# A change to a kernel

A Trainium2 kernel in raw Bass. Each change is traced through the code before it is run; then its result is given, and at the end why.

## The inputs

From the reference program:

~~~python
D_MODEL = 1024
BATCH = 1
SEQ = 256
DEPTH = 1
DEC_BATCH = 8
DEC_SEQ = 1
PAST_LEN = 256
PAGE_SIZE = 128
H_A = 4
DK_A = 128
DV_A = 128
W_A = H_A * DV_A
HGRN_CHUNK = 64
H_B = 4
DK_B = 64
DV_B = 2 * DK_B
QK_B = H_B * 2 * DK_B
W_B = H_B * DV_B
Q_BLOCK = 128
NEG_INF = -1e30
N_EXPERTS = 32
TOP_K = 4
D_FF = D_MODEL
SWIGLU_LIMIT = 7.0
SWIGLU_ALPHA = 1.702
MOE_BLOCK = 128
EPS = 1e-6
IN_SPLITS = (W_A, 2 * W_A, 3 * W_A, 4 * W_A, 4 * W_A + QK_B, 4 * W_A + 2 * QK_B,
             4 * W_A + 2 * QK_B + W_B, 4 * W_A + 2 * QK_B + W_B + D_MODEL)
D_IN = 4 * W_A + 2 * QK_B + W_B + 2 * D_MODEL
kernel_name = 'hgrn2_diffattn_moe_decoder_step'
~~~

The reference program's inputs, by name, type and shape:

~~~text
x_prompt: float32 [1, 256, 1024]
x_sample: float32 [8, 1, 1024]
cache_k: float32 [1, 20, 128, 4, 128]
cache_v: float32 [1, 20, 128, 4, 128]
state_hgrn: float32 [1, 8, 4, 128, 128]
page_table: int32 [8, 2]
c_prompt: float32 [1, 1024]
c_sample: float32 [8, 1024]
w_mod: float32 [1, 1024, 6144]
b_mod: float32 [1, 6144]
g_pre_mix: float32 [1, 1024]
g_post_mix: float32 [1, 1024]
g_pre_ffn: float32 [1, 1024]
g_post_ffn: float32 [1, 1024]
w_in: float32 [1, 1024, 5632]
hgrn_lb: float32 [2, 512]
g_hgrn: float32 [1, 4, 128]
lam_q1: float32 [1, 64]
lam_k1: float32 [1, 64]
lam_q2: float32 [1, 64]
lam_k2: float32 [1, 64]
g_subln: float32 [1, 128]
w_proj_a: float32 [1, 512, 1024]
w_proj_b: float32 [1, 512, 1024]
w_out: float32 [1, 1024, 1024]
w_router: float32 [1, 1024, 32]
b_router: float32 [1, 32]
w_gate_up: float32 [1, 32, 1024, 2048]
b_gate_up: float32 [1, 32, 2048]
w_down: float32 [1, 32, 1024, 1024]
b_down: float32 [1, 32, 1024]
~~~

## The kernel

This version passes the check below. Parts that the changes do not touch are left out, as marked.

~~~python
import math
from contextlib import ExitStack
import numpy as np
import concourse.bass as bass
from concourse import mybir
F32 = mybir.dt.float32
BF16 = mybir.dt.bfloat16
I32 = mybir.dt.int32
U32 = mybir.dt.uint32
ALU = mybir.AluOpType
ACT = mybir.ActivationFunctionType
AX = mybir.AxisListType.X
P = 128
D = 1024
KC = D // P
TP = 256
NS = 8
T = TP + NS
NCH = 3
# ... lines 20 to 22 left out
CHUNK = 64
NHC = TP // CHUNK
# ... lines 25 to 27 left out
E = 32
TOPK = 4
M = 32
MAXB = E + T * TOPK // M + 1
# ... lines 32 to 100 left out
AUX_ORDER = ["vt"] + [f"xt{k}" for k in range(KC)] + ["mt0"] + """
# ... lines 102 to 106 left out
CHUNKS = [2, 0, 1]
AUX = {n: i for i, n in enumerate(AUX_ORDER)}
# ... lines 109 to 111 left out
def build(nc, a, o):
    ctx = ExitStack()
    with ctx:
# ... lines 115 to 117 left out
        def S(name):
            if name not in sems:
                sems[name] = ctx.enter_context(nc.semaphore(name))
            return sems[name]
        big = sb("big", [P, (NSLOT - 1) * UNIT])
# ... lines 123 to 151 left out
        biases = sb("biases", [96, 2 * D], BF16)
        sel = sb("sel", [96, E], BF16)
        zeros = sb("zeros", [96, P], BF16)
# ... lines 155 to 159 left out
        tab = sb("tab", [1, E + 1], I32)
# ... lines 161 to 165 left out
        PB = [ctx.enter_context(nc.psum_tensor(f"PB{i}", [P, 512], F32)) for i in range(8)]
        def C(name, rows=P):
            at, w = CONST[name]
            return cst[0:rows, at:at + w]
        ident = C("ident")
# ... lines 171 to 174 left out
        AQ, FG, LN, GC, KK, KD, ET, OA, OB = (
# ... lines 176 to 196 left out
        xn = wide[:, :].rearrange("p (c d) -> p c d", c=NCH)
# ... lines 198 to 239 left out
        def sv(n, lo=0, hi=None, rows=P, r0=0):
            s, w = sm[n]
            return small[r0:rows, s + lo:s + (w if hi is None else hi)]
        mo = {}
# ... lines 244 to 257 left out
        mask = cst[:, dead + 896:dead + 992].rearrange("p (c e) -> p c e", c=NCH)
# ... lines 259 to 263 left out
        mo["Pg"] = cst[:, dead + 512:dead + 608]
        square = modf[:, 0:D]
        ysq = modf[:, 0:512]
        ffn_scale = [(0, D, gates[:, 0:D])]
        ffn_shift = [(0, 512, tok[:, :]), (512, D, gpost[:, :])]
        ffn_scale_s = [(0, 768, attf[0:NS, :]), (768, D, C("sbias", NS)[:, 0:256])]
        ffn_shift_s = [(0, 512, modf[0:NS, 1024:1536]), (512, D, gpre[0:NS, :])]
        x1r = big[:, 3 * UNIT:3 * UNIT + NCH * D].rearrange("p (c d) -> p c d", c=NCH)
        g2r = big[:, 4 * UNIT:4 * UNIT + 2 * D].rearrange("p (s d) -> p s d", s=2)
        outr = big[:, 5 * UNIT:5 * UNIT + NCH * D].rearrange("p (c d) -> p c d", c=NCH)
        acc_of = {(0, 0): PB[0], (0, 1): PB[1], (1, 0): PB[2], (1, 1): PB[3]}
        GU = PB[4]
        DN, MISC, ACC2 = (PB[5 + ((AUX["pos"] + 1) + i) % 3] for i in range(3))
        def acc(c, half):
            return acc_of[c, half][:, :]
# ... lines 279 to 286 left out
        def aux(name):
            return PB[5 + (AUX[name] + 1) % 3]
        rows_of = [P, P, NS]
# ... lines 290 to 303 left out
        def _(sp):
            wmod = a["w_mod"][0].rearrange("(k p) n -> p k n", p=P)
            win = a["w_in"][0].rearrange("(k p) n -> p k n", p=P)
            def load_pa():
                w = a["w_proj_a"][0].rearrange("(h p) n -> p h n", p=P)
                sp.wait_ge(S("self_ready"), 1)
                sp.wait_ge(S("pd_ready"), H)
                sp.dma_start(pa_tile[0], w[:, :, 0:512]).then_inc(S("pa0_landed"), 16)
                sp.wait_ge(S("ms_ready"), 1)
                sp.dma_start(pa_tile[1], w[:, :, 512:1024]).then_inc(S("pa1_landed"), 16)
            for dst, src in ((vrows[VC:VC + 8, :], a["c_prompt"].rearrange("a (k p) -> (a k) p", p=P)),
                             (vrows[VC + 8:VC + 72, :], a["c_sample"].rearrange("a (k p) -> (a k) p", p=P)),
                             (ident, a["consts"][:, 0:P])):
                sp.dma_start(dst, src).then_inc(S("small_loaded"), 16)
            sp.dma_start(x[:, 0:2, :], a["x_prompt"][0].rearrange("(c p) d -> p c d", p=P)).then_inc(S("x_loaded"), 16)
            for n, u in enumerate(UNITS):
                if n >= 4:
                    sem, value = after_unit(n - 4)
                    sp.wait_ge(S(sem), value)
# ... lines 323 to 337 left out
                sp.dma_start(dst, src).then_inc(S(f"piece{n % 4}_landed"), 16)
            def load_unit(n):
# ... lines 340 to 344 left out
                sp.dma_start(unit_slot(n), src).then_inc(unit_landed(n)[0], 16)
            sp.wait_ge(S("merge_full"), 2 * KC)
            sp.wait_ge(S("st_stored"), 16)
            for h in range(2):
                sp.wait_ge(S(f"s0_{h}_stored"), 32)
            for n in range(4):
                load_unit(n)
            sp.wait_ge(S("merge_free"), 2 * KC)
            load_unit(7)
            sp.wait_ge(S("out_stored"), 32)
            load_unit(8)
            sp.wait_ge(S("yo_full"), 4)
# ... lines 357 to 362 stand in the diff
            sp.wait_ge(S("aux_full"), AUX["rt1"] + 1)
            load_unit(9)
            sp.wait_ge(S("tab_ready"), 1)
            for n in range(NSLOT, NLOAD):
                e, u = (n - NSLOT) // NU, (n - NSLOT) % NU
                if n == NSLOT or u == 0:
                    before = sp.value_load(used_tab[0:1, e:e + 1], min_val=0, max_val=NU * MAXB)
                sp.wait_ge(S("w_used"), before + (u + 1))
                load_unit(n)
            before = sp.value_load(used_tab[0:1, E - 2:E - 1], min_val=0, max_val=NU * MAXB)
            sp.wait_ge(S("w_used"), before + NU)
            sp.dma_start(x1r[:, 0:2, :], x_spill[0:TP, :].rearrange("(c p) d -> p c d", p=P)).then_inc(S("x1_back"), 16)
            sp.dma_start(g2r[:, 0, :], bass.AP(g_rows.tensor, 9 * D, [[0, P], [1, D]])).then_inc(S("g2_loaded"), 16)
            for j in range(4):
                cols = slice(j * 256, (j + 1) * 256)
                sp.dma_start(x1r[32 * j:32 * j + NS, 2, 0:256], x_spill[TP:T, cols]).then_inc(S("x1_back"), 16)
                sp.dma_start(g2r[32 * j:32 * j + NS, 1, 0:256], g_rows[1, 1:9, cols]).then_inc(S("g2_loaded"), 16)
            for j in range(2):
                sp.wait_ge(S("final_ready"), 2)
                sp.dma_start(o[1][:, 0, j * 256:(j + 1) * 256], outr[32 * j:32 * j + NS, 2, 0:256]
                             ).then_inc(S("samples_stored"), 16)
            sp.wait_ge(S("samples_stored"), 64)
        @block.gpsimd
        def _(pool):
# ... lines 387 to 445 left out
            for which, (g, first) in enumerate(((1, 0), (2, 2), (1, 2), (2, 0))):
                for i in range(2):
                    j = first + i
# ... lines 449 to 455 left out
            pool.memset(xn[:, 2, :], 0.0).then_inc(S("zeroed"), 1)
            for which, parts in ((3, ffn_scale_s), (2, ffn_shift_s)):
                for lo, hi, dst in parts:
                    pool.dma_start(dst, g_rows[which, 1:9, lo:hi]).then_inc(S("ffn_loaded"), 16)
            for lo, hi, dst in ffn_shift:
                pool.dma_start(dst, bass.AP(g_rows.tensor, 2 * 9 * D + lo, [[0, P], [1, hi - lo]])
                               ).then_inc(S("ffn_loaded"), 16)
            pool.wait_ge(S("merge_free"), 2 * KC)
# ... lines 464 to 480 stand in the diff
                    pool.dma_start(b_down[half][32 * j:32 * j + 32, :], a["b_down"][0, :, half * 512:(half + 1) * 512]
                                   ).then_inc(S("bdown_loaded"), 16)
            pool.wait_ge(S("x1_back"), 80)
            pool.wait_ge(S("scaled"), 1)
            pool.tensor_tensor(outr[:, 0, :], outr[:, 0, :], x1r[:, 0, :], ALU.add).then_inc(S("first_ready"), 1)
        @block.tensor
        def _(pe):
            def begin(name):
                if AUX[name] >= 3:
                    pe.wait_ge(S("aux_free"), AUX[name] - 2)
                return aux(name)
            def full(mm):
                mm.then_inc(S("aux_full"), 1)
# ... lines 494 to 497 left out
            def tr(out, in_, n=P):
                return pe.transpose(out, in_, ident[0:n, 0:n])
            pe.wait_ge(S("small_loaded"), 16 * 8)
            full(tr(begin("vt")[:, 0:NV], vrows[0:NV, :], NV))
# ... lines 502 to 513 left out
            def mods_after(u, half):
                for _ in range(MODS_AFTER[2 * IN_ORDER.index(u) + half]):
                    mod_part(*mods.pop(0))
            def mod_cols(name, g):
# ... lines 518 to 521 left out
                full(mm)
# ... lines 523 to 542 left out
            def in_tok(u, *between):
                names = IN_NAMES[u]
                banks = [proj_bank(n) for n in names]
                for half in range(2):
                    w = unit("in", u, half)
                    for c in range(2):
                        for k in range(KC):
                            mm = pe.matmul(banks[c][:, half * 256:(half + 1) * 256], hT[:, k, c * P:(c + 1) * P],
                                           w[:, k * 256:(k + 1) * 256], start=(k == 0), stop=(k == KC - 1))
                        if half:
                            mm.then_inc(S("proj_full"), 1)
                        for step in between[3 * half + c]:
                            step[0](*step[1:])
                    for k in range(KC):
                        j = k % 4
                        mm = pe.matmul(banks[2][32 * j:32 * j + 32, half * 256:(half + 1) * 256], hT[:, k, T - 32:T],
                                       w[:, k * 256:(k + 1) * 256], start=(k < 4), stop=(k >= 4))
                    mm.then_inc(S("proj_full" if half else "tok_half"), 1)
                    mods_after(u, half)
                    for step in between[3 * half + 2]:
                        step[0](*step[1:])
            def x_T(k):
                bank = begin(f"xt{k}")
                pe.wait_ge(S("xn_ready"), 1)
                for c in range(NCH):
                    n = rows_of[c]
                    mm = tr(bank[:, c * P:c * P + n], xn[0:n, c, k * P:(k + 1) * P], n)
                full(mm)
# ... lines 571 to 621 left out
            def value_rows(name):
                bank = begin(name)
                pe.wait_ge(S("cst_loaded"), 16)
# ... lines 625 to 637 left out
            def outer(h):
                banks = [begin(f"ou{h}{b}") for b in range(2)]
                pe.wait_ge(S("aux_free"), AUX["kks"] + 1)
# ... lines 641 to 667 left out
            def out_b(h):
                bank = begin(f"ob{h}")
                pe.wait_ge(S("aux_free"), AUX[f"pt{h}"] + 1)
# ... lines 671 to 675 left out
            def sample_scores():
                bank = begin("ss")
                pe.wait_ge(S("cst_loaded"), 16)
# ... lines 679 to 699 left out
            def sample_outputs():
                bank = begin("sv")
                pe.wait_ge(S("vals_ready"), 1)
                for h in range(H):
                    mm = pe.matmul(bank[:, h * NS:(h + 1) * NS], vals[:, h * P:(h + 1) * P],
                                   C("onehot_e")[:, h:E:H], start=True, stop=True)
                full(mm)
            def state_outputs():
                bank = begin("so")
                pe.wait_ge(S("vals_ready"), 2)
                for h in range(H):
                    mm = pe.matmul(bank[:, h * NS:(h + 1) * NS], vals[:, h * P:(h + 1) * P],
                                   C("onehot_e")[:, 0:NS], start=True, stop=True)
                full(mm)
            def head_sums(branch, sq):
                for i in range(3):
                    bank = begin(f"n{branch}{i}")
                    pe.wait_ge(S(f"sq{branch}_ready"), 1)
                    full(pe.matmul(bank[:, 0:352], C("ones"), sq[:, i * 352:(i + 1) * 352], start=True, stop=True))
            def logit_consts():
                bank = begin("lc")
                pe.wait_ge(S("wr_loaded"), 32)
                pe.wait_ge(S("aux_free"), AUX["mt1"] + 1)
# ... lines 723 to 727 left out
                full(mm)
# ... lines 729 to 755 left out
            def branch(name, src, first):
                for s in range(KC):
                    if first + s == 2:
# ... lines 759 to 764 left out
                    i = first + s
# ... lines 766 to 791 left out
            def x1_T(c, first, *names):
                n = rows_of[c]
                for i, name in enumerate(names):
                    bank = begin(name)
                    pe.wait_ge(S("x1_half"), first + (2 if c == 2 else i + 1))
                    for q in range(KC // len(names)):
# ... lines 798 to 807 stand in the diff
                        pe.wait_ge(S("x1T0_copied"), k // 4 + 1)
                    else:
                        pe.wait_ge(S("x1T1_ready" if k < 4 else "x1T1_copied"), 1)
                    mm = pe.matmul(bank[0:n, 0:E], hT[:, k, c * P:c * P + n], (wr if c == 2 else wrA)[:, k, :],
                                   start=(k == 0), stop=(k == KC - 1))
                full(mm)
            out_rows(0, 0).then_inc(S("yo_full"), 1)
            pe.wait_ge(S("yt_ready"), 2)
            for i in range(2):
                full(pe.matmul(begin(f"ys{i}")[0:NS, :], samples_of, ytile[:, i * 512:(i + 1) * 512],
                               start=True, stop=True))
            out_rows(0, 1).then_inc(S("yo_full"), 1)
            x1_T(2, 0, "xs")
            out_rows(1, 0).then_inc(S("yo_full"), 1)
            x1_T(0, 2, "xa0", "xa1")
# ... lines 823 to 842 stand in the diff
                for c in range(2):
                    for half in range(2):
                        for j in range(4):
                            rows = slice(32 * j, 32 * j + 32)
                            pe.matmul(acc(c, half)[rows, :], gate_T[rows, c * E:(c + 1) * E], b_down[half][rows, :],
# ... lines 848 to 854 left out
            def gather():
                for c in range(NCH):
                    for j in range(4):
                        by_row = xn[:, c, :].rearrange("t (u g i r) -> t g u r i", u=4, g=4, r=2)[:, j]
                        mm = pe.matmul(MISC[32 * j:32 * j + 32, 0:256], mo["Pm"][:, c * M:(c + 1) * M],
                                       by_row, start=(c == 0), stop=(c == NCH - 1))
                mm.then_inc(S("gathered"), 1)
            def scatter_prompt(last, chunks=(0, 1)):
                for c in chunks:
                    for half in range(2):
                        mm = pe.matmul(acc(c, half), mo["PgT"][64 * half:64 * half + 64, c * P:(c + 1) * P],
                                       mo["y"][64 * half:64 * half + 64, :], start=False, stop=last,
                                       tile_position=(64 * half, 0))
                return mm
            def scatter_samples(last):
                for j in range(4):
                    rows = slice(64 * (j // 2), 64 * (j // 2) + 64)
                    mm = pe.matmul(ACC2[32 * j:32 * j + NS, 0:256], mo["PgT"][rows, TP:T],
                                   mo["y"][rows, (j % 2) * 256:(j % 2 + 1) * 256], start=False, stop=last,
                                   tile_position=(64 * (j // 2), 32 * j))
                mm.then_inc(S("scattered"), 1)
            def gates_T():
                for c in range(NCH):
                    n = rows_of[c]
                    for j in range(4):
# ... lines 880 to 896 stand in the diff
                first = pe.value_load(tab[0:1, e:e + 1], min_val=0, max_val=MAXB)
                last = pe.value_load(tab[0:1, e + 1:e + 2], min_val=1, max_val=MAXB)
                with pe.Fori(first, last) as b:
                    pe.wait_ge(S("xT_ready"), b + 1)
                    pe.wait_ge(S("pgT_ready"), b + 1)
                    for j in range(4):
                        pe.matmul(GU[32 * j:32 * j + 32, :], sel[:, e:e + 1].to_broadcast([96, M]), groups(biases[:, :])[:, j // 2, j % 2],
                                  start=True, stop=False)
                    for u in range(4):
                        pe.wait_ge(*unit_landed(e * NU + u))
                        w = unit_slot(e * NU + u)
                        for r in range(2):
                            for j in range(4):
                                mm = pe.matmul(GU[32 * j:32 * j + 32, :], mo["xT"][:, (2 * u + r) * M:(2 * u + r + 1) * M],
# ... lines 911 to 923 left out
                    for u in range(2):
                        pe.wait_ge(*unit_landed(e * NU + 4 + u))
                        w = unit_slot(e * NU + 4 + u)
                        for r in range(4):
                            for half in range(2):
                                j = 2 * half + r % 2
                                mm = pe.matmul(DN[32 * j:32 * j + 32, :], mo["actT"][:, (4 * u + r) * M:(4 * u + r + 1) * M],
                                               w[:, r * D + half * 512:r * D + (half + 1) * 512],
                                               start=(u == 0 and r < 2), stop=(u == 1 and r >= 2))
                        mm.then_inc(S("w_used"), 1)
            nblocks = pe.value_load(tab[0:1, E:E + 1], min_val=1, max_val=MAXB)
            pe.wait_ge(S("y_ready"), nblocks + 1)
            pe.wait_ge(S("pgT_ready"), nblocks + 1)
# ... lines 937 to 940 left out
            for j in range(4):
                mm = pe.matmul(GU[32 * j:32 * j + 32, 0:1], C("onehot_e"), sv("y2", 4, 5), start=True, stop=True)
            mm.then_inc(S("samples_summed"), 1)
        @block.scalar
        def _(act):
            chain = {}
            def do(ins, sem="act_link"):
                chain[sem] = chain.get(sem, 0) + 1
                ins.then_inc(S(sem), 1)
                act.wait_ge(S(sem), chain[sem])
# ... lines 951 to 961 left out
            for c in range(NCH):
                n = rows_of[c]
                do(act.activation(hTf[0:n, 0:D], x[0:n, c, :], ACT.Square,
                                  accum_out=sv("ssq", c, c + 1, n)))
            do(act.activation(sv("rs"), sv("ssq"), ACT.Sqrt, scale=1.0 / D, bias=eps[:, :]), "rms_ready")
            act.wait_ge(S("vt_ready"), 2)
            do(act.activation(sv("lb", 4, 12), sv("lb", 4, 12), ACT.Exp), "lbe_ready")
            for k in range(KC):
                act.wait_ge(S("aux_full"), AUX[f"xt{k}"] + 1)
                act.wait_ge(S("aux_free"), AUX[f"xt{k}"])
                do(act.activation(hT[:, k, :], aux(f"xt{k}")[:, 0:T], ACT.Copy))
                act.nop().then_inc(S("aux_free"), 1)
# ... lines 974 to 977 left out
            def take(dst, name, j, func=ACT.Copy, **kw):
# ... lines 979 to 986 left out
            def take_rows(name, dst):
                for c in range(2):
                    do(act.activation(dst[:, c, :], bank(f"{name}{c}")[:, :], ACT.Copy), "proj_free")
                if name == "va":
                    act.wait_ge(S("aux_full"), AUX["vbT"] + 1)
                do(act.activation(tok[:, :], bank(f"{name}s")[:, :], ACT.Copy), "proj_free")
            for j in range(H):
                take(QT, "bq", j, scale=0.125)
                if j == 0:
                    act.dma_start(cst[:, P:], a["consts"][:, P:]).then_inc(S("cst_loaded"), 16)
# ... lines 997 to 1027 left out
            do(act.activation(KDf, GCf, ACT.Exp, scale=-1.0), "eg_ready")
# ... lines 1029 to 1038 left out
            act.wait_ge(S("aux_free"), AUX["ob3"] + 1)
            for j in range(KC):
                take(gaT, "ga", j, ACT.Sigmoid)
            for j in range(KC):
# ... lines 1043 to 1045 left out
                if j == 5:
                    act.wait_ge(S("ms_ready"), 1)
                    do(act.activation(GCf, GCf, ACT.Ln, bias=eps[:, :]))
                    do(act.activation(GCf, GCf, ACT.Exp, scale=-0.5), "hrms_ready")
# ... lines 1050 to 1052 left out
            act.wait_ge(S("aux_free"), AUX["na0"])
            for i in range(3):
                act.wait_ge(S("aux_full"), AUX[f"na{i}"] + 1)
                do(act.activation(LNf[:, i * 352:(i + 1) * 352], aux(f"na{i}")[:, 0:352], ACT.Ln, scale=1.0 / DV,
                                  bias=eps[:, :]))
                act.nop().then_inc(S("aux_free"), 1)
            do(act.activation(LNf, LNf, ACT.Exp, scale=-0.5), "hrms_ready")
            def y_square(c, i):
                n = rows_of[c]
                if c == 2:
                    act.wait_ge(S("aux_full"), AUX[f"ys{i}"] + 1)
# ... lines 1064 to 1067 left out
                do(act.activation(ysq[0:n, :], src[0:n, :], ACT.Square,
                                  accum_out=sv("y2", 2 * c + i, 2 * c + i + 1, n)), "squares_ready")
            def x1T_copy(c, i, name):
                act.wait_ge(S("aux_full"), AUX[name] + 1)
                do(act.activation(hT[:, 4 * i:4 * i + 4, c * P:(c + 1) * P],
                                  aux(name)[:, :].rearrange("p (k t) -> p k t", k=4), ACT.Copy), f"x1T{c}_copied")
                act.nop().then_inc(S("aux_free"), 1)
            act.wait_ge(S("rows_stored"), 144)
            for step, c in enumerate(CHUNKS):
                n = rows_of[c]
                y_square(c, 0)
                if c == 1:
                    act.wait_ge(S("aux_free"), AUX["xa0"])
                    for i in range(2):
                        x1T_copy(0, i, f"xa{i}")
                y_square(c, 1)
                act.wait_ge(S("squares_summed"), 2 * step + 1)
                do(act.activation(sv("rs", c, c + 1, n), sv("rs", c, c + 1, n), ACT.Sqrt, scale=1.0 / D,
                                  bias=eps[0:n, :]), "roots_ready")
                for i in range(2):
                    act.wait_ge(S("x1_half"), 2 * step + i + 1)
# ... lines 1089 to 1100 stand in the diff
                do(act.activation(sv("ge", 4 * c, 4 * c + 4, n), sv("top", 8 * c, 8 * c + 4, n), ACT.Exp,
                                  bias=sv("gr", c, c + 1, n), accum_out=sv("gs", c, c + 1, n)), "ge_ready")
            act.wait_ge(S("tab_ready"), 1)
            nblocks = act.value_load(tab[0:1, E:E + 1], min_val=1, max_val=MAXB)
            with act.Fori(0, nblocks) as b:
                act.wait_ge(S("w_used"), b * NU + 4)
                act.activation(mo["sig"], GU[0:64, :], ACT.Sigmoid, scale=ALPHA).then_inc(S("sig_ready"), 1)
                act.wait_ge(S("gates_turned"), b + 2)
                act.activation(mo["PgT"], GU[:, 0:T], ACT.Copy).then_inc(S("pgT_ready"), 1)
                act.wait_ge(S("w_used"), b * NU + NU)
                act.activation(mo["y"], DN[:, :], ACT.Copy).then_inc(S("y_ready"), 1)
# ... lines 1112 to 1115 left out
            for c in range(2):
                for half in range(2):
                    do(act.activation(outr[:, c, half * 512:(half + 1) * 512], acc(c, half), ACT.Square,
                                      accum_out=sv("y2", 2 * c + half, 2 * c + half + 1)), "m2_ready")
                act.wait_ge(S("m2_summed"), c + 1)
                do(act.activation(sv("rs", c, c + 1), sv("ssq", c, c + 1), ACT.Sqrt, scale=1.0 / D,
                                  bias=eps[:, :]), "mrms_ready")
            act.wait_ge(S("samples_summed"), 1)
            do(act.activation(sv("rs", 2, 3), GU[:, 0:1], ACT.Sqrt, scale=1.0 / D, bias=eps[:, :]), "mrms_ready")
# ... lines 1125 to 1139 left out
        def _(dve):
            chain = {}
            def do(ins, sem="dve_link"):
                chain[sem] = chain.get(sem, 0) + 1
                ins.then_inc(S(sem), 1)
                dve.wait_ge(S(sem), chain[sem])
            def bank(name):
                dve.wait_ge(S("aux_full"), AUX[name] + 1)
# ... lines 1148 to 1153 left out
            def stt(out, x0, s, x1, op0, op1, sem="dve_link"):
                do(dve.scalar_tensor_tensor(out, x0, s, x1, op0, op1), sem)
# ... lines 1156 to 1162 left out
            dve.nop().then_inc(S("aux_free"), 1)
            dve.nop().then_inc(S("vt_ready"), 1)
# ... lines 1165 to 1168 left out
            dve.nop().then_inc(S("vt_ready"), 1)
# ... lines 1170 to 1174 left out
            for c in range(NCH):
                n = rows_of[c]
                ts(xn[0:n, c, :], x[0:n, c, :], sv("rs", c, c + 1, n), None, ALU.mult)
            dve.nop().then_inc(S("xn_ready"), 1)
            def mod_rows(g):
# ... lines 1180 to 1189 left out
                else:
                    tt(mod[64:128, g, :], mod[64:128, g, :], gpost[64:128, :], ALU.mult)
                    stt(mod[0:64, g, :], mod[0:64, g, :], 1.0, gpre[:, :], ALU.add, ALU.mult)
                dve.nop().then_inc(S("mod_free"), 1)
# ... lines 1194 to 1202 left out
            def free():
                dve.nop().then_inc(S("aux_free"), 1)
            mod_rows(0)
            b = bank("mt0")
            dve.wait_ge(S("aux_free"), AUX["mt0"])
# ... lines 1208 to 1223 left out
            dve.nop().then_inc(S("lam_dots"), 1)
# ... lines 1225 to 1233 left out
            def rows_out(name, dst, ready=None):
                copy(dst, bank(name)[0:dst.shape[0], 0:dst.shape[1]])
                free()
                if ready:
                    dve.nop().then_inc(S(ready), 1)
            def query(b):
# ... lines 1240 to 1244 left out
                dve.nop().then_inc(S("k_used"), 1)
            def biased(h, m):
# ... lines 1247 to 1254 left out
                dve.nop().then_inc(S("s_ready"), 1)
            def difference(h):
# ... lines 1257 to 1264 left out
                dve.nop().then_inc(S("pd_ready"), 1)
# ... lines 1266 to 1285 left out
            dve.wait_ge(S("cst_loaded"), 16)
# ... lines 1287 to 1305 left out
            dve.nop().then_inc(S("f_ready"), 1)
# ... lines 1307 to 1312 left out
            dve.nop().then_inc(S("gc_ready"), 1)
            probs(1)
            for h in range(H):
                last = GC[:, h, CHUNK - 1:TP:CHUNK].unsqueeze(2).to_broadcast([P, NHC, CHUNK])
                tt(LN[:, h, 0:TP].rearrange("p (c t) -> p c t", c=NHC), last,
                   GC[:, h, 0:TP].rearrange("p (c t) -> p c t", c=NHC), ALU.subtract)
            dve.nop().then_inc(S("gd_ready"), 1)
# ... lines 1320 to 1323 left out
            dve.nop().then_inc(S("hg_qk"), 1)
# ... lines 1325 to 1330 left out
            dve.nop().then_inc(S("self_ready"), 1)
# ... lines 1332 to 1335 left out
            dve.nop().then_inc(S("ss_ready"), 1)
            dve.wait_ge(S("egl_ready"), 1)
            tt(LN[:, :, 0:TP], LN[:, :, 0:TP], KK[:, :, 0:TP], ALU.mult)
            dve.nop().then_inc(S("hg_k2"), 1)
# ... lines 1340 to 1349 left out
            dve.nop().then_inc(S("pair_ready"), 1)
# ... lines 1351 to 1376 left out
            def sample_state(h):
# ... lines 1378 to 1385 left out
                dve.nop().then_inc(S("s0_ready"), 1)
            def head_sum(branch, msf):
# ... lines 1388 to 1391 left out
                dve.nop().then_inc(S("ms_ready"), 1)
            def head_norm(branch, OT, ms, msf):
# ... lines 1394 to 1396 left out
                else:
                    for h in range(H):
                        stt(OT[:, h, :], OT[:, h, :], sv("gsl"), ms[:, h, :], ALU.mult, ALU.mult)
                dve.nop().then_inc(S("oF_ready"), 1)
# ... lines 1401 to 1409 left out
            dve.nop().then_inc(S("state_ready"), 1)
# ... lines 1411 to 1417 left out
            copy(vals, PB[4][:, :], "vals_ready")
# ... lines 1419 to 1426 left out
            dve.nop().then_inc(S("ob_ready"), 1)
# ... lines 1428 to 1439 left out
            copy(vals, PB[4][:, :], "vals_ready")
# ... lines 1441 to 1443 left out
            dve.nop().then_inc(S("oa_ready"), 1)
# ... lines 1445 to 1452 left out
            for h in range(H):
                stt(OA[:, h, :], OA[:, h, :], VT[:, VGA + h:VGA + h + 1], agT[:, h, :], ALU.mult, ALU.mult)
# ... lines 1455 to 1466 left out
            def y_gain(c, i):
                n = rows_of[c]
                dve.wait_ge(S("squares_ready"), 4 * CHUNKS.index(c) + i + 1)
# ... lines 1470 to 1472 left out
                tt(xn[0:n, c, cols], src[0:n, :], G[0:n, c // 2, cols], ALU.mult)
                if c == 2:
                    free()
            def residual(c):
                n = rows_of[c]
                tt(sv("rs", c, c + 1, n), sv("y2", 2 * c, 2 * c + 1, n), sv("y2", 2 * c + 1, 2 * c + 2, n), ALU.add,
                   "squares_summed")
                dve.wait_ge(S("roots_ready"), 2 * CHUNKS.index(c) + 1)
                do(dve.reciprocal(sv("rs", c, c + 1, n), sv("rs", c, c + 1, n)))
                for i in range(2):
                    cols = slice(i * 512, (i + 1) * 512)
# ... lines 1484 to 1496 stand in the diff
                for lo, hi, row in ffn_scale_s if c == 2 else ffn_scale:
                    stt(xn[0:n, c, lo:hi], x[0:n, c, lo:hi], sv("rs2", c, c + 1, n), row, ALU.mult, ALU.mult)
                for lo, hi, row in ffn_shift_s if c == 2 else ffn_shift:
                    tt(xn[0:n, c, lo:hi], xn[0:n, c, lo:hi], row, ALU.add)
                dve.nop().then_inc(S("h2_ready"), 1)
            def read_logits(c):
                n = rows_of[c]
                at = E if c == 2 else 0
                stt(lg[0:n, c, :], bank(f"rt{c}")[0:n, 0:E], sv("rs2", c, c + 1, n), sv("lcon", at, at + E, n),
# ... lines 1506 to 1522 stand in the diff
            residual(2)
            do(dve.memset(cst[:, dead + 512:dead + 1088], 0.0))
            do(dve.memset(zeros[:, :], 0.0), "zeros_ready")
            scale2(2)
# ... lines 1527 to 1531 left out
            dve.nop().then_inc(S("xsT_ready"), 1)
            free()
            scale2(0)
            h2_rows(0)
# ... lines 1536 to 1549 stand in the diff
            eq3 = mo["eq"].rearrange("p (g m) -> p g m", m=M)
            g3 = sv("grel").unsqueeze(2).to_broadcast([P, NCH * TOPK, M])
            ge3 = sv("ge").unsqueeze(2).to_broadcast([P, NCH * TOPK, M])
            eq_sum = mo["eq"].rearrange("p (c k m) -> p c m k", c=NCH, k=TOPK)
            P3 = mo["Pm"].rearrange("p (c m) -> p c m", c=NCH)
            eqG3 = mo["eqG"].rearrange("p (g m) -> p g m", m=M)
            eqG_sum = mo["eqG"].rearrange("p (c k m) -> p c m k", c=NCH, k=TOPK)
            Pg3 = mo["Pg"].rearrange("p (c m) -> p c m", c=NCH)
            pos = bank("pos")[:, 0:NCH * E].rearrange("p (c e) -> p c e", c=NCH)
            stt(sv("first"), pos[:, :, 0], 1.0, mask[:, :, 0], ALU.add, ALU.mult)
            do(dve.scalar_tensor_tensor(P3, C("iota_slot").unsqueeze(1).to_broadcast([P, NCH, M]), 1.0,
                                        sv("first").unsqueeze(2).to_broadcast([P, NCH, M]), ALU.add, ALU.is_equal), "P_ready")
            over = mo["eq"][:, 0:9 * E].rearrange("p (e s) -> p e s", e=E)
            dve.wait_ge(S("totals_full"), 1)
            tt(over, GU[:, 0:E].unsqueeze(2).to_broadcast([P, E, 9]),
# ... lines 1565 to 1578 stand in the diff
            free()
            tt(picked, onehot, place.unsqueeze(2).to_broadcast([P, NCH, TOPK, E]), ALU.mult)
            do(dve.tensor_reduce(sv("g", 0, 2 * TOPK), picked[:, 0:2, :, :].rearrange("p c k e -> p (c k) e"), AX, ALU.add))
            do(dve.tensor_reduce(sv("g", 2 * TOPK, 3 * TOPK, NS), picked[0:NS, 2, :, :], AX, ALU.add))
            copy(sv("grel"), sv("g"))
            do(dve.tensor_tensor(eq3, iota, g3, ALU.is_equal))
            for step, c in enumerate(CHUNKS):
                n = rows_of[c]
# ... lines 1587 to 1589 left out
                pick = picked[:, c, :, :]
                tt(pick[0:n], onehot[0:n, c, :, :], sv("ge", 4 * c, 4 * c + 4, n).unsqueeze(2).to_broadcast([n, TOPK, E]), ALU.mult)
                do(dve.tensor_reduce(lg[0:n, c, :], pick[0:n].rearrange("p k e -> p e k"), AX, ALU.add))
            do(dve.transpose(gate_T, lg.rearrange("p c e -> p (c e)")), "gate_T_ready")
            nblocks = dve.value_load(tab[0:1, E:E + 1], min_val=1, max_val=MAXB)
            with dve.Fori(0, nblocks) as b:
# ... lines 1596 to 1606 left out
                dve.tensor_scalar(mo["lin"], GU[64:128, :], 1.0 + LIMIT, 1.0 - LIMIT, ALU.min, ALU.max
# ... lines 1608 to 1610 left out
                dve.scalar_tensor_tensor(mo["lin"], GU[0:64, :], LIMIT, mo["lin"], ALU.min, ALU.mult
                                         ).then_inc(S("gu_free"), 1)
                dve.wait_ge(S("gu_free"), b + 1)
                for h in range(2):
                    cols = slice(h * 256, (h + 1) * 256)
                    mm = dve.scalar_tensor_tensor(act_rows[64 * h:64 * h + 64, :], mo["sig"][:, cols], SIG_MAX,
                                                  mo["lin"][:, cols], ALU.min, ALU.mult)
                mm.then_inc(S("act_ready"), 1)
                dve.wait_ge(S("act_ready"), b + 1)
                dve.transpose(mo["actT"].rearrange("p (k m) -> p k m", m=M),
                              act_rows.rearrange("p (u i r) -> p u r i", u=2, r=4)).then_inc(S("actT_ready"), 1)
                dve.wait_ge(S("gathered"), b + 2)
                dve.transpose(mo["xT"], MISC[:, 0:256]).then_inc(S("xT_ready"), 1)
            dve.wait_ge(S("x1_back"), 80)
            dve.wait_ge(S("g2_loaded"), 80)
            for c in range(2):
# ... lines 1627 to 1631 left out
                for half in range(2):
                    cols = slice(half * 512, (half + 1) * 512)
                    stt(outr[:, c, cols], acc(c, half), sv("rs", c, c + 1), g2r[:, 0, cols], ALU.mult, ALU.mult)
                if c == 0:
                    dve.nop().then_inc(S("scaled"), 1)
                else:
                    tt(outr[:, c, :], outr[:, c, :], x1r[:, c, :], ALU.add)
                    dve.nop().then_inc(S("final_ready"), 1)
            dve.wait_ge(S("mrms_ready"), 3)
            do(dve.reciprocal(sv("rs", 2, 3), sv("rs", 2, 3)))
            stt(outr[:, 2, 0:256], ACC2[:, 0:256], sv("rs", 2, 3), g2r[:, 1, 0:256], ALU.mult, ALU.mult)
            tt(outr[:, 2, 0:256], outr[:, 2, 0:256], x1r[:, 2, 0:256], ALU.add)
            dve.nop().then_inc(S("final_ready"), 1)
# ... lines 1645 to 1664 left out
~~~

## The check

Each version is built for the chip and then run in the instruction-level simulator with its race detector on. The run must end, and the outputs must be finite and agree with the reference within bounds. A version can fail by a data race, a semaphore race, a deadlock, NaN or inf, wrong values, a read of memory that it has not written, or a refusal by the build. The simulator fills memory that was never written with NaN and refuses most reads of bytes that still belong to an earlier tile.

## Change 1, to the kernel above

~~~diff
--- before.py
+++ after.py
@@ -357,6 +357,7 @@
             for n in (4, 5):
                 load_unit(n)
             sp.wait_ge(S("x_spilled"), 48)
+            sp.wait_ge(S("squares_ready"), 4 * NCH)
             sp.wait_ge(S("h2_ready"), NCH)
             sp.wait_ge(S("aux_full"), AUX["xb1"] + 1)
             load_unit(6)
@@ -464,17 +465,18 @@
             for lo, hi, dst in ffn_scale:
                 pool.dma_start(dst, bass.AP(g_rows.tensor, 3 * 9 * D + lo, [[0, P], [1, hi - lo]])
                                ).then_inc(S("ffn_loaded"), 16)
+            pool.wait_ge(S("cst_loaded"), 16)
+            pool.tensor_copy(sel[:, :], C("onehot_e", 96)).then_inc(S("sel_ready"), 1)
             pool.wait_ge(S("x1_ready"), 1)
             pool.dma_start(x_spill[TP:T, :], x[0:NS, 2, :]).then_inc(S("x_spilled"), 16)
             for c in range(2):
                 pool.wait_ge(S("x1_ready"), c + 2)
                 pool.dma_start(x_spill[c * P:(c + 1) * P, :], x[:, c, :]).then_inc(S("x_spilled"), 16)
-            pool.wait_ge(S("cst_loaded"), 16)
-            pool.tensor_copy(sel[:, :], C("onehot_e", 96)).then_inc(S("sel_ready"), 1)
-            pool.wait_ge(S("h2_ready"), NCH)
+            pool.tensor_tensor(xn[:, 1, :], x[:, 1, :], ffn_scale[0][2], ALU.mult).then_inc(S("h2_ready"), 1)
+            pool.wait_ge(S("h2_ready"), NCH + 1)
             for lo, hi, row in ffn_shift:
                 pool.tensor_tensor(xn[:, 1, lo:hi], xn[:, 1, lo:hi], row, ALU.add).then_inc(S("h2_ready"), 1)
-            pool.wait_ge(S("h2_ready"), NCH + 2)
+            pool.wait_ge(S("h2_ready"), NCH + 3)
             pool.wait_ge(S("roots_ready"), 2 * NCH)
             for j in range(4):
                 for half in range(2):
@@ -798,10 +800,17 @@
                         k = 4 * i + q
                         mm = tr(bank[:, q * n:(q + 1) * n], x[0:n, c, k * P:(k + 1) * P], n)
                     full(mm)
+            def keep_busy(bank, n):
+                for _ in range(n):
+                    pe.matmul(bank[:, 2 * P:3 * P], ident, C("ones"), start=True, stop=True)
+            def zero(bank, n):
+                pe.matmul(bank[:, 0:n], zeros[:, :], biases[:, 0:n], start=True, stop=False)
             def logits(c):
                 n = rows_of[c]
                 bank = begin(f"rt{c}")
                 for k in range(KC):
+                    if c == 1 and k == 4:
+                        keep_busy(GU, 3)
                     if c == 2:
                         pe.wait_ge(S("xsT_ready"), 1)
                     elif c == 0:
@@ -823,20 +832,32 @@
             logits(2)
             out_rows(1, 1).then_inc(S("yo_full"), 1)
             logits(0)
+            pe.wait_ge(S("vals_ready"), 2)
+            pe.wait_ge(S("zeros_ready"), 1)
+            for half in range(2):
+                zero(acc(0, half), 512)
+            keep_busy(GU, 8)
             x1_T(1, 4, "xb0", "xb1")
             logits(1)
             bank = begin("pos")
-            for c, blocks in ((2, (2,)), (0, (2, 0)), (1, (2, 0, 1))):
-                for b in blocks:
-                    pe.wait_ge(S("mask_ready"), CHUNKS.index(b) + 1)
-                    mm = pe.matmul(bank[:, c * E:(c + 1) * E], C("tri") if b == c else C("ones"), mask[:, b, :],
-                                   start=(b == blocks[0]), stop=(b == blocks[-1]))
-            full(mm)
-            for b in CHUNKS:
-                mm = pe.matmul(GU[:, 0:E], C("ones"), mask[:, b, :], start=(b == 2), stop=(b == 1))
-            mm.then_inc(S("totals_full"), 1)
-            def zero(bank, n):
-                pe.matmul(bank[:, 0:n], zeros[:, :], biases[:, 0:n], start=True, stop=False)
+            def places(c, b, first, last):
+                return pe.matmul(bank[:, c * E:(c + 1) * E], C("tri") if b == c else C("ones"), mask[:, b, :],
+                                 start=first, stop=last)
+            def totals(b):
+                return pe.matmul(GU[:, 0:E], C("ones"), mask[:, b, :], start=(b == 2), stop=(b == 1))
+            pe.wait_ge(S("mask_ready"), 1)
+            places(2, 2, True, True)
+            places(0, 2, True, False)
+            totals(2)
+            pe.wait_ge(S("mask_ready"), 2)
+            places(0, 0, False, True)
+            places(1, 2, True, False)
+            places(1, 0, False, False)
+            totals(0)
+            keep_busy(MISC, 6)
+            pe.wait_ge(S("mask_ready"), 3)
+            full(places(1, 1, False, True))
+            totals(1).then_inc(S("totals_full"), 1)
             def down_biases():
                 pe.wait_ge(S("bdown_loaded"), 16 * 8)
                 pe.wait_ge(S("gate_T_ready"), 1)
@@ -880,17 +901,16 @@
                         mm = pe.matmul(GU[32 * j:32 * j + 32, c * P:c * P + n], mo["Pg"][0:n, c * M:(c + 1) * M],
                                        ident[0:n, 0:n], start=True, stop=True, tile_position=(0, 32 * j))
                 mm.then_inc(S("gates_turned"), 1)
-            pe.wait_ge(S("zeros_ready"), 1)
-            pe.wait_ge(S("sel_ready"), 1)
-            for c in range(2):
-                for half in range(2):
-                    zero(acc(c, half), 512)
             pe.wait_ge(S("P_ready"), 1)
-            pe.wait_ge(S("h2_ready"), NCH + 2)
+            pe.wait_ge(S("h2_ready"), NCH + 3)
             gather()
+            for half in range(2):
+                zero(acc(1, half), 512)
             pe.wait_ge(S("aux_free"), AUX["rt1"] + 1)
             zero(ACC2, 256)
+            pe.wait_ge(S("sel_ready"), 1)
             pe.wait_ge(S("tab_ready"), 1)
+            keep_busy(GU, 4)
             for e in range(E):
                 if e == 2:
                     down_biases()
@@ -1089,12 +1109,15 @@
                     cols = slice(i * 512, (i + 1) * 512)
                     do(act.activation(square[0:n, cols], x[0:n, c, cols], ACT.Square,
                                       accum_out=sv("s2", 2 * c + i, 2 * c + i + 1, n)), "squares_ready")
+                if c == 1:
+                    act.wait_ge(S("aux_free"), AUX["xb1"])
+                    x1T_copy(1, 1, "xb1")
                 act.wait_ge(S("squares_summed"), 2 * step + 2)
                 do(act.activation(sv("rs2", c, c + 1, n), sv("rs2", c, c + 1, n), ACT.Sqrt, scale=1.0 / D,
                                   bias=eps[0:n, :]), "roots_ready")
-                if c == 1:
-                    act.wait_ge(S("aux_free"), AUX["xb1"])
-                    x1T_copy(1, 1, "xb1")
+            act.wait_ge(S("h2_ready"), NCH)
+            act.wait_ge(S("root_ready"), 1)
+            do(act.activation(xn[:, 1, :], xn[:, 1, :], ACT.Copy, scale=sv("rs2", 1, 2)), "h2_ready")
             for step, c in enumerate(CHUNKS):
                 n = rows_of[c]
                 act.wait_ge(S("top_ready"), step + 1)
@@ -1484,13 +1507,18 @@
                     stt(x[0:n, c, cols], xn[0:n, c, cols], sv("rs", c, c + 1, n), x[0:n, c, cols], ALU.mult, ALU.add,
                         "x1_half")
                 dve.nop().then_inc(S("x1_ready"), 1)
-            def scale2(c):
+            def sum2(c):
                 n = rows_of[c]
                 dve.wait_ge(S("squares_ready"), 4 * CHUNKS.index(c) + 4)
                 tt(sv("rs2", c, c + 1, n), sv("s2", 2 * c, 2 * c + 1, n), sv("s2", 2 * c + 1, 2 * c + 2, n), ALU.add,
                    "squares_summed")
+            def root2(c):
+                n = rows_of[c]
                 dve.wait_ge(S("roots_ready"), 2 * CHUNKS.index(c) + 2)
                 do(dve.reciprocal(sv("rs2", c, c + 1, n), sv("rs2", c, c + 1, n)))
+            def scale2(c):
+                sum2(c)
+                root2(c)
             def h2_rows(c):
                 n = rows_of[c]
                 dve.wait_ge(S("ffn_loaded"), 16 * 7)
@@ -1506,17 +1534,22 @@
                     ALU.mult, ALU.add)
                 dve.wait_ge(S("aux_free"), AUX[f"rt{c}"])
                 free()
-            def route(c):
+            def pick(c):
                 n = rows_of[c]
                 do(dve.max(sv("top", 8 * c, 8 * c + 8, n), lg[0:n, c, :]))
                 ts(sv("gr", c, c + 1, n), sv("top", 8 * c, 8 * c + 1, n), -1.0, None, ALU.mult)
                 dve.nop().then_inc(S("top_ready"), 1)
                 do(dve.max_index(sv("idx", 8 * c, 8 * c + 8, n).bitcast(U32), sv("top", 8 * c, 8 * c + 8, n), lg[0:n, c, :]))
                 copy(sv("idf", 8 * c, 8 * c + 8, n), sv("idx", 8 * c, 8 * c + 8, n).bitcast(U32))
+            def masked(c):
+                n = rows_of[c]
                 tt(onehot[0:n, c, :, :], C("iota_e", n).unsqueeze(1).to_broadcast([n, TOPK, E]),
                    sv("idf", 8 * c, 8 * c + 4, n).unsqueeze(2).to_broadcast([n, TOPK, E]), ALU.is_equal)
                 do(dve.tensor_reduce(mask[0:n, c, :], onehot[0:n, c, :, :].rearrange("p k e -> p e k"), AX, ALU.add),
                    "mask_ready")
+            def route(c):
+                pick(c)
+                masked(c)
             dve.wait_ge(S("zeroed"), 2)
             y_gain(2, 0)
             y_gain(2, 1)
@@ -1536,14 +1569,18 @@
             y_gain(1, 0)
             read_logits(2)
             route(2)
+            do(dve.memset(mo["PgT"], 0.0), "pgT_ready")
+            do(dve.memset(tab[0:1, :], 0))
             y_gain(1, 1)
             residual(1)
             read_logits(0)
             copy(hT[:, 0:4, P:2 * P], bank("xb0")[:, :].rearrange("p (k t) -> p k t", k=4), "x1T1_ready")
             free()
-            route(0)
-            scale2(1)
-            stt(xn[:, 1, :], x[:, 1, :], sv("rs2", 1, 2), ffn_scale[0][2], ALU.mult, ALU.mult, "h2_ready")
+            sum2(1)
+            pick(0)
+            root2(1)
+            dve.nop().then_inc(S("root_ready"), 1)
+            masked(0)
             read_logits(1)
             route(1)
             iota = C("iota_slot").unsqueeze(1).to_broadcast([P, NCH * TOPK, M])
@@ -1565,14 +1602,12 @@
                C("steps").unsqueeze(1).to_broadcast([P, E, 9]), ALU.is_gt)
             do(dve.tensor_reduce(sv("nb"), over, AX, ALU.add))
             do(dve.tensor_tensor_scan(sv("incl"), C("ones")[:, 0:E], sv("nb"), 0.0, ALU.mult, ALU.add))
-            do(dve.memset(tab[0:1, :], 0))
             copy(tab[0:1, 1:E + 1], sv("incl", rows=1))
             ts(used_tab[0:1, :], sv("incl", rows=1), -1.0, float(NU), ALU.add, ALU.mult)
             dve.nop().then_inc(S("tab_ready"), 1)
             dve.wait_ge(S("gathered"), 1)
             dve.transpose(mo["xT"], MISC[:, 0:256]).then_inc(S("xT_ready"), 1)
             do(dve.memset(mo["y"], 0.0), "y_ready")
-            do(dve.memset(mo["PgT"], 0.0), "pgT_ready")
             dve.nop().then_inc(S("gates_turned"), 1)
             tt(sv("cmp"), sv("incl"), sv("nb"), ALU.subtract)
             stt(place, sv("cmp").unsqueeze(1).to_broadcast([P, NCH, E]), float(M), pos, ALU.mult, ALU.add)
~~~

### Trace

1. Hunks in order.
   - SP: new wait `squares_ready >= 12` ahead of `load_unit(6)`.
   - Pool: the `sel` copy moves up. A new `tensor_tensor` forms `xn[:,1,:]` from `x[:,1,:]` and the scale row in `gates`. The `h2_ready` thresholds become 4 and 6.
   - PE: `keep_busy` and `zero` are defined early. There are dummy matmuls on GU and MISC. acc(0,·) is zeroed before `x1_T(1,...)`, acc(1,·) after `gather()`. The place and total matmuls are interleaved. The `sel_ready` wait moves later.
   - ACT: `x1T_copy(1, 1, "xb1")` moves before the last root, and a scaled Copy of `xn[:,1,:]` is added.
   - DVE: `scale2` and `route` are split, the memsets of `PgT` and `tab` move up, and `root_ready` is new.

2. Count of `h2_ready`. DVE's `h2_rows(2)` and `h2_rows(0)` give 1 and 2. Pool's product gives 3, ACT's Copy 4, and the two `ffn_shift` parts 5 and 6. ACT waits 3, Pool waits 4 then 6, the gather waits 6. Can different increments meet the 3? Pool's product follows `x1_ready >= 3`. DVE raises that after `residual(1)`, which stands after both `h2_rows` calls. So the third increment is always Pool's and the fourth always ACT's.

3. ACT's `do(..., "h2_ready")` has chain value 1, so its closing wait is `h2_ready >= 1`, already true. It therefore does not prove that the Copy completed. Does a later ACT instruction need that Copy? The next ones read `top`, `gr` and write `ge`, `gs`, not `xn`. The consumer is Pool at 4, and the increment sits on the Copy itself, so it fires on completion. No harm follows from the weak wait.

4. Operands of the Pool product. `x[:,1,:]` is final at `x1_ready` 3, because the residual stt's go through `do` on `x1_half`. `xn[:,1,:]` was last read by those same stt's. The `gates` row arrives by DMA, and Pool itself has no `ffn_loaded` wait before the product. DVE runs `dve.wait_ge(S("ffn_loaded"), 16 * 7)` in `h2_rows(0)` before `residual(1)`. The DMAs number 2 + 2 + 2 + 1 = 7, so 112 means all landed, and `x1_ready` 3 carries that to Pool. All operands are SBUF, so Pool's lack of a PSUM path does not arise.

5. ACT's scale operand `sv("rs2", 1, 2)` is [128,1]. `root2(1)` runs the reciprocal through `do`, then a nop raises `root_ready`, so the nop follows completion. The Trainium skill's ScalarE page allows a per-partition pointer scale. Algebra: (x·g)·r + shift equals the former (x·r)·g + shift.

6. SP and slot 6. Formerly `h2_ready` 3 implied that chunk 1's squares were done, since the DVE product used `rs2`. Pool's product does not use them, so ACT could still be squaring `x[:,1,:]`. The added line waits `squares_ready >= 12`: four per chunk, two y squares and two x squares, three chunks. The spills (48), transposes (`xb1`) and Pool's read (3) are also waited for. The gap is covered.

7. A cycle among ACT, DVE and PE? ACT performs both chunk-1 squares (count 12), then waits for `aux_free` at `xb1`. DVE frees `xb0` before `sum2(1)`, so that wait depends on nothing later. PE fills `xb1` after `x1_half` 6 from `residual(1)`. ACT then waits `squares_summed` 6, which `sum2(1)` gives needing only `squares_ready` 12. ACT's root raises `roots_ready` to 6 and `root2(1)` proceeds. ACT's `h2_ready` 3 needs Pool, which needs `x1_ready` 3. No edge runs back, and the ACT ge loop is not needed by `route(1)`.

8. Early zeroing of acc(0,·), PB[0] and PB[1]. Could y of chunk 0 still be read there? `logits(0)` precedes it on PE and needs both `x1T0_copied`. Those follow transposes waiting `x1_half` 3 and 4, that is `residual(0)`, which followed `y_gain(0,·)` and the root of its y squares. The bodies of `out_rows` and the source selection are left out; with acc(c,half) as source the order holds. `residual(1)` then uses PB[2] and PB[3], other banks. acc(1,·) is zeroed after `h2_ready` 6, which lies past `x1_ready` 3.

9. `zero` multiplies `zeros` by `biases[:, 0:512]`, so those bytes must have been written, product with zero or not. Did `sel_ready`, now later, stand for the loading of `biases`? The writer of `biases` is in left-out lines. The printed Pool lines after the `xn[:,2,:]` memset do not touch it. That memset raises `zeroed`, DVE waits for `zeroed` 2 before `residual(2)`, and `zeros_ready` follows. Pool work before the memset that raised `zeroed` is thus still covered through `zeros_ready`. A load finished by some other engine cannot be judged here. `sel` itself is read first in the expert loop, after the moved wait.

10. GU dummies. GU is PB[4], and both `copy(vals, PB[4][:, :], "vals_ready")` reads are closed by `vals_ready >= 2` ahead of the first dummies. Each dummy has start=True, which clears the whole bank's bits. In `logits(1)` it runs before `totals(2)`, and the rt1 group is in another bank. Between `totals(2)`, `totals(0)` and `totals(1)` no GU dummy stands. The last four follow `tab_ready`, after DVE's read of GU into `over`; the loop's bias matmul starts afresh.

11. MISC dummies. MISC is PB[5 + (pos+2)%3]; given the PE begin order xb1, rt1, pos, that is xb1's bank. Its reader is ACT's `x1T_copy`, and `logits(1)` already waited `x1T1_copied`. So no collision, and the dummies precede `gather()` on the same engine.

12. Place sums. The starts at (2,2), (0,2) and (1,2) each clear the pos bank's bits. (0,0) comes before (1,2), so group 0 is complete when cleared; (1,0) and (1,1) then add with bits set. `totals` starts at 2 and adds 0 and 1. Each `mask_ready` threshold 1, 2, 3 precedes the use of chunk 2, 0, 1.

13. DVE names. `def pick(c)` is later overwritten by `pick = picked[:, c, :, :]` in the same function. `route(1)`, the last caller, has run by then. `zero` and `keep_busy` are defined before first use, and `places` closes over `bank = begin("pos")`.

14. Early memsets. `tab` is its own tensor, and its readers on PE and ACT wait for `tab_ready`. `PgT` is an overlay whose lines are left out. Its zero still precedes ACT's write, which needs `gates_turned` 2, and `pgT_ready` still starts at 1 from DVE. Whether it lies over bytes alive during chunk 1 is not printed; `y`, by contrast, stays late.

15. Weighing. Every printed order closes. The riskiest new access is Pool's product, closed by `pool.wait_ge(S("x1_ready"), c + 2)` with c = 1. The unseen doubts are the overlay of `PgT` (wrong values or a race) and the writer of `biases`. The forecast is a pass.

Verdict before the run: it passes the check (chance of passing: 77 in 100).

### Result

The version passed the check. It also gave the right result on a Trainium2 chip.

## Why change 1 passed

A near version failed with a data race:

~~~text
RaceCondition: Single-core race (core 0)
WRITE(big) without proper synchronization with prior op READ(big) which is Activation instruction #119, but this WRITE is only synchronized with Activation instructions through #118. The current op is SDMA packets on HWDGE queue of SP (qSPDynamicHW) engines 0,1,2,3,4,5,6,7,8,9,10,11,12,13,14,15 (#66 on engine 0).
Prior Instruction I-7552 : ACT Activation wait:S[x1_half]>=5 out=[dt.float32@mod_set:[[1536, 128], [1, 512]], dt.float32@small_set+448:[[672, 128], [1, 1]]] in=[dt.float32@big_set+25600:[[36864, 128], [1, 512]], 0, 1, 0] func=ActivationFunctionType.Square  update:S[squares_ready]++1
[cut]
~~~

From that version to this one:

~~~diff
--- before.py
+++ after.py
@@ -358,4 +358,5 @@
                 load_unit(n)
             sp.wait_ge(S("x_spilled"), 48)
+            sp.wait_ge(S("squares_ready"), 4 * NCH)
             sp.wait_ge(S("h2_ready"), NCH)
             sp.wait_ge(S("aux_full"), AUX["xb1"] + 1)
~~~

The fragile place is an SP load behind that line, most likely `load_unit(6)`, which overwrites bytes of `big` where `x` of chunk 1 lay. Its `h2_ready >= NCH` used to imply that ACT had finished squaring that chunk. The third increment was DVE's stt after `scale2(1)`, and that function waits for `squares_ready` 12.

Now the third increment is Pool's product `x[:,1,:]` times the scale row. It needs only `x1_ready` 3, which `residual(1)` gives, so it can run beside or before ACT's squares.

The added `sp.wait_ge(S("squares_ready"), 4 * NCH)` restores the edge. Each of three chunks raises the semaphore four times, so 12 means that every square has completed.

The near version lacks exactly this line. Its message names a `WRITE(big)` from SP's queue against an ACT Square waiting `x1_half>=5`. That is step 2, i = 0, the first square of `x[:, 1, :]`. The message does not name the load; `load_unit(6)` is likely, as the added line stands directly in that load's chain of waits.

The deciding rule comes from the code and the message: a count orders only what its increments follow. The chip run gave the right result too; the near version on a chip is not run.

The trace in hindsight. Step 6 decided it: it named ACT still squaring `x[:,1,:]` and the line that covers it, exactly the near version's race. Step 15 ranks Pool's product as riskiest instead.

Step 8 is false in "`residual(1)` then uses PB[2] and PB[3]": its printed lines read `xn`, `x` and small statistics; the y reads are in `y_gain` and `y_square`.

Left-out lines carry step 2 (the call `h2_rows(2)`), step 6 (where unit 6 lies), step 8 (the y sources), step 9 (the writer of `biases`; a memset's completion alone would not cover an earlier Pool-issued DMA) and step 11 (`AUX_ORDER`).

The pass settles, for the simulator, the doubts about the `PgT` overlay and `biases`.

To carry over. When the last increment of a counted semaphore moves to another engine, list what the old producer had waited for, and check that every buffer reuse gated by that count still waits for those readers.
